# A change to a kernel

A Trainium2 kernel in raw Bass for eight cores. Each change is traced through the code before it is run; then its result is given, and at the end why.

## The inputs

From the reference program:

~~~python
D_MODEL = 1024
BATCH = 1
SEQ = 16384
DEPTH = 1
HEAD_DIM = 64
ATT_GROUPS = ((128, 1), (512, 4), (2048, 16))
HEADS_PER_GROUP = 4
N_ATT_HEADS = HEADS_PER_GROUP * len(ATT_GROUPS)
ATT_WIDTH = N_ATT_HEADS * HEAD_DIM
ATT_MERGED = HEADS_PER_GROUP * HEAD_DIM
BLK = 128
POOL_WINDOWS = (2, 4, 8, 16)
POOL_GROUP_WIDTH = 3 * D_MODEL // 16
POOL_WIDTH = POOL_GROUP_WIDTH * len(POOL_WINDOWS)
D_FF = 4 * D_MODEL
N_IN = 3 * ATT_WIDTH + POOL_WIDTH + 2 * D_MODEL
NORM_EPS = 1e-6
ALIBI_MAX_BIAS = 8.0
def setup_inputs(seed: int = 0) -> dict:
    key = jax.random.key(seed)
    ks = jax.random.split(key, 12)
    f32 = jnp.float32
    def nrm(k, shape, fan_in):
        return jax.random.normal(k, shape, f32) * (fan_in ** -0.5)
    def gain(k, shape):
        return 1.0 + 0.02 * jax.random.normal(k, shape, f32)
    return {
        "x": jax.random.normal(ks[0], (BATCH, SEQ, D_MODEL), f32),
        "norm_mix_g": gain(ks[1], (DEPTH, D_MODEL)),
        "w_in": nrm(ks[2], (DEPTH, D_MODEL, N_IN), D_MODEL),
        "w_att_out": nrm(ks[3], (DEPTH, ATT_MERGED, D_MODEL), ATT_MERGED),
        "w_pool_grp": nrm(ks[4], (DEPTH, len(POOL_WINDOWS), POOL_GROUP_WIDTH, POOL_GROUP_WIDTH),
                          POOL_GROUP_WIDTH),
        "pool_scale": 1.0 + 0.1 * jax.random.normal(ks[5], (DEPTH, POOL_WIDTH), f32),
        "w_pool_out": nrm(ks[6], (DEPTH, POOL_WIDTH, D_MODEL), POOL_WIDTH),
        "w_out": nrm(ks[7], (DEPTH, D_MODEL, D_MODEL), D_MODEL),
        "norm_mlp_g": gain(ks[8], (DEPTH, D_MODEL)),
        "w_mlp_in": nrm(ks[9], (DEPTH, D_MODEL, D_FF), D_MODEL),
        "w_mlp_out": nrm(ks[10], (DEPTH, D_FF, D_MODEL), D_FF),
        "norm_final_g": gain(ks[11], (D_MODEL,)),
    }
~~~

## The kernel

This version passes the check below. Parts that the changes do not touch are left out, as marked.

~~~python
from contextlib import ExitStack
import numpy as np
import concourse.bass as bass
import concourse.mybir as mybir
from concourse.bass_utils import run_bass_kernel_spmd
F32 = mybir.dt.float32
BF16 = mybir.dt.bfloat16
ALU = mybir.AluOpType
AF = mybir.ActivationFunctionType
NCORES = 8
TOK = 2048
KB = 1024
# ... lines 13 to 23 stand in the diff
AHEAD_SQ = 4
ALLB = (0, 1, 2, 3, 4, 5, 6, 7)
# ... lines 26 to 33 stand in the diff
    def __init__(self):
        self.fills = [0] * 8
        self.turn = {}
        self.at = {}
        self.by = {}
    def take(self, key, pool, by):
        i = self.turn.get(pool, 0)
        self.turn[pool] = i + 1
        b = pool[i % len(pool)]
        self.fills[b] += 1
        self.at[key] = (b, self.fills[b])
        self.by[key] = by
def blocks(gi):
# ... lines 47 to 53 stand in the diff
STAT_OF = {i: n for n, (lo, hi) in enumerate(X_STATS) for i in range(lo, hi)}
def chain_shape(key):
    kind = key[0]
    if kind in ("k", "q"):
        return 8, 512
    if kind == "tr":
# ... lines 60 to 71 left out
CH_PARTS = ([(0, 0, 0, 128)], [(0, 128, 0, 64), (1, 0, 64, 64)], [(1, 64, 0, 128)],
            [(2, 0, 0, 128)], [(2, 128, 0, 64), (3, 0, 64, 64)], [(3, 64, 0, 128)])
def maps(gi):
# ... lines 75 to 92 stand in the diff
        n = first + int((i - lo + 1) * step) - at
        out += [("tr", i)] + chains[at:at + 1] + [("hk", i)] + chains[at + 1:at + n]
# ... lines 95 to 124 stand in the diff
    d, nb = DIL[gi], blocks(gi)
    def part(r, j):
        lo, hi = max(j, 1), min(j + 1, nb)
        return r, j, lo, hi - lo + 1
# ... lines 129 to 136 left out
    if gi == 1:
        return [(2 * u + 1, [2 * u, 2 * u + 1]) for u in range(8)]
    return [(9 * p + 2 * q + 2, [9 * p + 2 * q + i for i in range(3)]) for p in range(2) for q in range(4)]
# ... lines 140 to 147 stand in the diff
        if (rr, jj) == (r, j):
            return o, lo
        o += 128 * n
    return None
def columns(gi, tile):
    return 128 * sum(n for _, _, _, n in TILES[gi][tile][1])
# ... lines 154 to 157 left out
    for key in BESIDE[gi]:
        n, w = chain_shape(key)
        at = 0
# ... lines 161 to 169 left out
def units_in(gi, slot):
    return [u for u, (last, _) in enumerate(UNITS[gi]) if last + LAG == slot]
def ended_in(gi, slot):
    return [key for key, _, end in PIECES[gi][slot] if end == chain_shape(key)[0]]
def out_tiles(gi, u):
    return [("pv", gi, u, 0)] if gi == 2 else [("pv", gi, u, hh) for hh in range(2)]
def plan_banks():
# ... lines 177 to 188 stand in the diff
                        by = "dve"
                    elif key[0] == "hk":
# ... lines 191 to 201 stand in the diff
                B.take((what, j, T), ALLB, "act" if what in ("ga", "gp") else "dve")
    for s in range(16):
        for half in range(2):
            B.take(("wo", s, half), ALLB, "dve")
# ... lines 206 to 219 left out
def build():
# ... lines 221 to 234 left out
    pscale_d = dram("pscale", [96, 8])
# ... lines 236 to 242 left out
    with es:
        arena = es.enter_context(nc.sbuf_tensor("arena", [128, ARENA_KB * 256], F32))
        psf = [es.enter_context(nc.psum_tensor("psf%d" % i, [128, 512], F32)) for i in range(8)]
        def V(off_kb, nbytes, dt=F32, pat=None, **kw):
            off = int(off_kb * KB)
            assert off % 4 == 0 and nbytes % 4 == 0 and off + nbytes <= ARENA_KB * KB, (off, nbytes)
            a = arena[:, off // 4:(off + nbytes) // 4]
            if dt == BF16:
                a = a.bitcast(BF16)
            if pat:
                a = a.rearrange(pat, **kw)
            return a
# ... lines 255 to 258 left out
        pscale = small[:, 8:16]
        ss, rs, rstd = small[:, 16:53], small[:, 53:90], small[:, 90:127]
        ss2, ms2, r2 = small[:, 128:144], small[:, 144:160], small[:, 160:176]
        ss3, rs3, rstd3 = small[:, 176:192], small[:, 192:208], small[:, 208:224]
        uThl = V(53.25, 2 * KB, BF16, "p (k t) -> p k t", k=8)
# ... lines 264 to 302 stand in the diff
        H_AT = [176, 180, 189, 193, 197, 201] + list(range(56, 96, 4))
        hbuf = [V(o, 4 * KB) for o in H_AT]
        gmlp_b, gfin_b = V(136, 4 * KB), V(140, 4 * KB)
        hb = [V(128 + 2 * i, 2 * KB, BF16) for i in range(3)]
        junk_c = V(134, 2 * KB, BF16)
# ... lines 308 to 315 left out
        w_att_v = w_att.rearrange("(k p) n -> p k n", p=128)
# ... lines 317 to 321 left out
        B = plan_banks()
        at, by = B.at, B.by
        def sem(name):
            return es.enter_context(nc.semaphore(name))
        ps_full = [sem("ps_full%d" % i) for i in range(8)]
        ps_done = [sem("ps_done%d" % i) for i in range(8)]
        x_in = [sem("x_in%d" % i) for i in range(NX)]
        xh_in = [sem("xh_in%d" % i) for i in range(NXH)]
        h_in = [sem("h_in%d" % i) for i in range(16)]
        w_ready = [sem("w_ready%d" % i) for i in range(NSLOT)]
        d_ready = [[sem("d%d_ready%d" % (what + 1, i)) for i in range(3)] for what in range(2)]
        ident_in, hone_in, gmix_in, pscale_in = sem("ident_in"), sem("hone_in"), sem("gmix_in"), sem("pscale_in")
        btab_in = {gi: sem("btab_in%d" % gi) for gi in (2, 1, 0)}
        ptab_in, grp_in, wat_in, wo_in = sem("ptab_in"), sem("grp_in"), sem("wat_in"), sem("wo_in")
# ... lines 336 to 342 stand in the diff
        def loaded(e, name):
            i = W_ORDER.index(name)
            e.wait_ge(w_ready[i % NSLOT], 16 * (i // NSLOT + 1))
        def d_loaded(e, fg, what):
            e.wait_ge(d_ready[what][fg % 3], 16 * (fg // 3 + 1))
        def full(e, key):
            b, n = at[key]
            e.wait_ge(ps_full[b], n)
            return psf[b]
        def emptied(e, keys):
            last = {}
            for key in keys:
                b, n = at[key]
                last[b] = max(n, last.get(b, 0))
            for b, n in sorted(last.items()):
                e.wait_ge(ps_done[b], n)
        def claim(e, key):
            b, n = at[key]
            if n > 1:
                e.wait_ge(ps_done[b], n - 1)
# ... lines 363 to 370 left out
        def x_loaded(e, i):
            if i <= 16:
                e.wait_ge(x_in[i % NX], 16 * (i // NX + 1))
            else:
                e.wait_ge(xh_in[(i - 17) % NXH], 16 * ((i - 17) // NXH + 1))
        def key_tokens(gi, n):
            d = DIL[gi]
            t0 = (n // d - 1) * 128 * d + n % d
# ... lines 379 to 404 left out
        def pe_program(pe):
# ... lines 406 to 409 left out
            def chain(key, first, end):
# ... lines 411 to 414 left out
                ps = claim(pe, key) if first == 0 else psf[at[key][0]]
# ... lines 416 to 444 left out
                elif kind == "pz":
                    _, cb, b0, _ = key
# ... lines 447 to 459 left out
                elif kind == "wc":
# ... lines 461 to 463 left out
                    for i in range(first, end):
                        g, c0, row, rows = CH_PARTS[m][i // 2]
# ... lines 466 to 470 left out
                else:
                    _, ch, q0 = key
                    cb = ch // 2
# ... lines 474 to 476 left out
                    for i in range(first, end):
                        q, part = divmod(i, len(CH_PARTS[ch]))
                        bl = 1 + q0 * 4 + q
                        g, _, row, rows = CH_PARTS[ch][part]
# ... lines 481 to 494 left out
                    inst.then_inc(ps_full[at[key][0]], 1)
            pe.wait_ge(ident_in, 16)
            for key in INPUT:
# ... lines 498 to 504 stand in the diff
                    o = (r * blocks(gi) + m - 1) * 128
                    return slice(o, o + 128 * n)
                def product(key, h, tile, r, j, m, o, n, start, stop):
                    c, lo = part_at(gi, tile, r, j)
                    c += 128 * (m - lo)
# ... lines 510 to 512 left out
                for slot in range(SLOTS[gi]):
                    if slot < len(TILES[gi]):
                        p, parts = TILES[gi][slot]
                        made(made_of(gi, slot))
                        ps = [claim(pe, ("s", gi, slot, hh)) for hh in range(2)]
                        o = 0
                        for i, (r, j, m, n) in enumerate(parts):
                            for hh in range(2):
                                rows = slice(64 * hh, 64 * hh + 64)
# ... lines 522 to 525 left out
                            o += 128 * n
                    for key, first, end in PIECES[gi][slot]:
                        chain(key, first, end)
# ... lines 529 to 537 stand in the diff
                        if gi == 2:
                            m, p = divmod(u, 2)
                            for hh in range(2):
# ... lines 541 to 558 left out
            pe.wait_ge(wat_in, 16)
            for j in range(8):
                jp = j // 2
# ... lines 562 to 566 left out
                for T in range(4):
# ... lines 568 to 570 left out
                    if j == 0 and T == 0:
                        pe.wait_ge(at_done, 16)
# ... lines 573 to 610 left out
        def targets(key):
# ... lines 612 to 631 left out
            if kind == "v":
                _, gi, n0, n1 = key
                b0 = v_block(gi, n0 % DIL[gi], n0 // DIL[gi])
                dst = Vb[gi][:, b0:b0 + n1 - n0, :].rearrange("p b (c x) -> p (b c) x", c=2)
                dst = dst.rearrange("p b (a n) -> p b a n", n=64)[:, :, 0:3:2, :]
                return [(dst, lambda ps: ps[:, :].rearrange("p (b a n) -> p b a n", a=2, n=64))]
            if kind == "pz":
                _, cb, b0, b1 = key
# ... lines 640 to 644 left out
            if kind == "pool":
                _, ch, q0 = key
                return [(pooled[:, ch, q0 * 512:(q0 + 1) * 512], w512)]
            if kind == "tr":
# ... lines 649 to 667 stand in the diff
                if key[0] == "gt":
                    act.wait_ge(pscale_in, 16)
                    for i in range(4):
                        g, kc = 2 * key[1] + i // 2, i % 2
                        inst = act.activation(out=grpT[0:96, g, kc, :], in_=ps[:, :].bitcast(BF16)[0:96, i * 192:(i + 1) * 192],
                                              func=AF.Copy, scale=pscale[0:96, 2 * g + kc:2 * g + kc + 1])
                else:
                    for dst, cut in targets(key):
                        if key[0] == "q":
                            inst = act.activation(out=dst, in_=cut(ps), func=AF.Copy, scale=0.125)
                        else:
                            inst = act.activation(out=dst, in_=cut(ps), func=AF.Copy)
                inst.then_inc(ps_done[at[key][0]], 1)
            def square(i):
                x_loaded(act, i)
                if i:
                    act.wait_ge(squared, i)
                act.activation(out=junk_a, in_=xs(i), func=AF.Square, accum_out=ss[:, i:i + 1]).then_inc(squared, 1)
                n = STAT_OF[i]
                lo, hi = X_STATS[n]
                if i == hi - 1:
                    if i == 0:
                        act.wait_ge(eps_set, 1)
                    act.wait_ge(squared, i + 1)
                    act.activation(out=rs[:, lo:hi], in_=ss[:, lo:hi], func=AF.Ln, scale=1.0 / 1024.0, bias=eps_c).then_inc(logged, 1)
                    act.wait_ge(logged, n + 1)
                    act.activation(out=rstd[:, lo:hi], in_=rs[:, lo:hi], func=AF.Exp, scale=-0.5).then_inc(rstd_done, 1)
            for i in range(AHEAD_SQ):
                square(i)
            for key in INPUT:
                if key[0] == "tr":
                    if key[1] + AHEAD_SQ < 17:
# ... lines 700 to 731 stand in the diff
                    for key in ended_in(gi, slot):
                        if by[key] == "act":
                            chain_out(key)
                        if key[0] == "tr" and key[1] + 2 < 37:
                            square(key[1] + 2)
# ... lines 737 to 748 stand in the diff
                    j2, T2 = divmod(it - 2, 4)
                    emptied(act, [("at", j2, T2), ("po", j2, T2)])
                for i, what in enumerate(("ga", "gp")):
                    key = (what, j, T)
                    act.activation(out=sg[it % 2][i], in_=w512(full(act, key)), func=AF.Sigmoid).then_inc(ps_done[at[key][0]], 1)
            def turned_out(s):
                key = ("mtr", s)
                act.activation(out=mT[:, 0:8, s * 128:(s + 1) * 128],
                               in_=full(act, key)[:, :].bitcast(BF16)[:, 0:1024].rearrange("p (c t) -> p c t", c=8),
                               func=AF.Copy).then_inc(ps_done[at[key][0]], 1)
            for s in range(16):
# ... lines 760 to 764 left out
                act.activation(out=junk_c, in_=hbuf[s], func=AF.Square, accum_out=ss2[:, s:s + 1]).then_inc(squared2, 1)
            turned_out(14)
            turned_out(15)
            no = 0
            for fg in range(NFG):
                for a in range(4):
                    for b in range(4):
                        key = ("hid", fg, b, a) if fg == 0 else ("hid", fg, a, b)
                        ps = full(act, key)
                        if no >= 2:
                            emptied(act, [hid_order[no - 2]])
                        act.activation(out=rtmp[no % 2], in_=w512(ps), func=AF.Relu).then_inc(relu_done, 1)
                        no += 1
            for s in range(16):
# ... lines 779 to 783 left out
                act.activation(out=junk_c, in_=hbuf[s], func=AF.Square, accum_out=ss3[:, s:s + 1]).then_inc(squared3, 1)
# ... lines 785 to 788 left out
        def dve_program(dve):
            def chain_out(key):
                ps = full(dve, key)
                if key[0] == "gt":
                    dve.wait_ge(pscale_in, 16)
# ... lines 794 to 805 left out
                inst.then_inc(ps_done[at[key][0]], 1)
            def normed(i):
# ... lines 808 to 814 left out
                dve.scalar_tensor_tensor(out=xn(i), in0=xs(i), scalar=rstd[:, i:i + 1], in1=gmix_b,
                                         op0=ALU.mult, op1=ALU.mult).then_inc(xn_done, 1)
# ... lines 817 to 819 left out
                normed(i)
            for key in INPUT:
                if by[key] == "dve":
# ... lines 823 to 850 stand in the diff
                    for key in ended_in(gi, slot):
                        if by[key] == "dve":
                            chain_out(key)
# ... lines 854 to 872 stand in the diff
                s = sg[it % 2]
                if it >= 2:
                    dve.wait_ge(merged_done, it - 1)
                for i, (gate, what) in enumerate((("ga", "at"), ("gp", "po"))):
                    key = (what, j, T)
                    emptied(dve, [(gate, j, T)])
                    dve.tensor_tensor(out=s[2 + i], in0=w512(full(dve, key)), in1=s[i], op=ALU.mult).then_inc(ps_done[at[key][0]], 1)
                emptied(dve, [("at", j, T), ("po", j, T)])
                dve.tensor_tensor(out=mergedT[:, j, T * 512:(T + 1) * 512], in0=s[2], in1=s[3], op=ALU.add).then_inc(merged_done, 1)
            dve.wait_ge(gmlp_in, 16)
            for s in range(16):
                dve.wait_ge(h_in[s], 16)
                for half in range(2):
                    key = ("wo", s, half)
                    hs = slice(half * 512, (half + 1) * 512)
                    dve.tensor_tensor(out=hbuf[s][:, hs], in0=w512(full(dve, key)), in1=hbuf[s][:, hs],
                                      op=ALU.add).then_inc(ps_done[at[key][0]], 1)
# ... lines 890 to 892 left out
                dve.tensor_tensor(out=hb[s % 3], in0=hbuf[s], in1=gmlp_b, op=ALU.mult).then_inc(hb_done, 1)
            dve.wait_ge(squared2, 16)
            dve.tensor_scalar(out=ms2, in0=ss2, scalar1=1.0 / 1024.0, scalar2=1e-6, op0=ALU.mult, op1=ALU.add).then_inc(ms_done, 1)
            dve.wait_ge(ms_done, 1)
            dve.reciprocal(out=r2, in_=ms2).then_inc(r2_done, 1)
            no = 0
            for fg in range(-1, NFG):
                if fg + 1 < NFG:
                    for a in range(4):
                        for b in range(4):
                            fc, T = (b, a) if fg == -1 else (a, b)
                            key = ("hid", fg + 1, fc, T)
                            ps = full(dve, key)
                            dve.wait_ge(relu_done, no + 1)
                            dve.scalar_tensor_tensor(out=hidT[(fg + 1) % 2][:, fc, T * 512:(T + 1) * 512], in0=w512(ps), scalar=0.0,
                                                     in1=rtmp[no % 2], op0=ALU.max, op1=ALU.mult).then_inc(ps_done[at[key][0]], 1)
                            no += 1
                if 0 <= fg and fg != NFG - 2:
                    if fg == 0:
                        dve.wait_ge(r2_done, 1)
                    for s in range(16):
                        for half in range(2):
# ... lines 915 to 917 left out
                            emptied(dve, [before])
                            dve.scalar_tensor_tensor(out=hbuf[s][:, hs], in0=w512(full(dve, key)), scalar=r2[:, s:s + 1],
                                                     in1=hbuf[s][:, hs], op0=ALU.mult, op1=ALU.add).then_inc(ps_done[at[key][0]], 1)
# ... lines 921 to 932 stand in the diff
            dve.wait_ge(rooted3, s + 1)
            dve.reciprocal(out=rstd3[:, s:s + 1], in_=rs3[:, s:s + 1]).then_inc(inverted3, 1)
            dve.wait_ge(inverted3, s + 1)
            dve.scalar_tensor_tensor(out=hbuf[s], in0=hbuf[s], scalar=rstd3[:, s:s + 1], in1=gfin_b,
                                     op0=ALU.mult, op1=ALU.mult).then_inc(scaled, 1)
        def pool_program(pool):
            one2 = float(np.frombuffer(np.uint32(0x3F803F80).tobytes(), dtype=np.float32)[0])
            def weights(i):
                name = W_ORDER[i]
                if i >= NSLOT:
                    full(pool, W_LAST[W_ORDER[i - NSLOT]])
                if name[:2] == "po":
                    g = int(name[2])
                    pool.dma_start(out=w_at[name][0:96], in_=w_po_v[:, g]).then_inc(w_ready[i % NSLOT], 16)
                    return
                if name[:2] == "pz":
                    col = 2304 + 256 * int(name[2])
                elif name[0] == "g":
                    col = (3072 if name[:2] == "ga" else 4096) + 256 * int(name[2])
                else:
# ... lines 953 to 996 stand in the diff
                w1, w2 = w_d(fg)
                if fg == 0:
                    full(pool, ("gp", 5, 3))
                    full(pool, ("ga", 5, 3))
                elif fg < 3:
# ... lines 1002 to 1014 left out
        def sp_program(sp):
            def load_x(i):
                if i <= 16:
                    if i >= NX:
                        sp.wait_ge(xn_done, i - NX + 1)
                    arrived = x_in[i % NX]
                else:
                    if i >= 17 + NXH:
                        sp.wait_ge(xn_done, i - NXH + 1)
                    arrived = xh_in[(i - 17) % NXH]
                gi, r = X_TILES[i]
                if gi == "main":
                    rows = slice(2048 + r * 128, 2048 + (r + 1) * 128)
                else:
                    rows = slice(2048 - 128 * DIL[gi] + r, 2048, DIL[gi])
                sp.dma_start(out=xs(i), in_=xh[rows, :]).then_inc(arrived, 16)
            def load_btab(gi):
                sp.dma_start(out=btab[gi], in_=btab_d[:, gi * 1024:(gi + 1) * 1024].rearrange("p (h q) -> p h q", h=4)
                             ).then_inc(btab_in[gi], 16)
# ... lines 1034 to 1054 stand in the diff
            sp.dma_start(out=gmlp_b, in_=gmlp_d).then_inc(gmlp_in, 16)
            sp.dma_start(out=gfin_b, in_=gfin_d).then_inc(gfin_in, 16)
            for T in range(4):
                full(sp, ("po", 7, T))
            sp.wait_ge(merged_done, 32)
            for s in range(6, 16):
                sp.dma_start(out=hbuf[s], in_=xh[2048 + s * 128:2048 + (s + 1) * 128, :]).then_inc(h_in[s], 16)
            for s in range(16):
                sp.wait_ge(scaled, s + 1)
                sp.dma_start(out=y[s * 128:(s + 1) * 128, :], in_=hbuf[s]).then_inc(y_out, 16)
            sp.wait_ge(y_out, 16 * 16)
# ... lines 1066 to 1136 left out
~~~

## The check

Each version is built for the chip and then run in the instruction-level simulator with its race detector on. The run must end, and the outputs must be finite and agree with the reference within bounds. A version can fail by a data race, a semaphore race, a deadlock, NaN or inf, wrong values, a read of memory that it has not written, or a refusal by the build. The simulator fills memory that was never written with NaN and refuses most reads of bytes that still belong to an earlier tile.

## Change 1, to the kernel above

~~~diff
--- before.py
+++ after.py
@@ -13,11 +13,11 @@
 ARENA_KB = 207
 NEG = -30000.0
 DIL = (1, 4, 16)
+ORDER = (0, 2, 1)
 NFG = 8
 NX, NXH = 6, 2
 NXN, NXNH = 4, 2
 NUH = 2
-NST = 2
 NPT = 8
 LAG = 1
 AHEAD_STT = 3
@@ -26,8 +26,8 @@
 DENSEB = (5, 6, 7)
 SB = (0, 1, 2)
 PVB = (3, 4)
-W_ORDER = (["k0", "q0", "v0", "k1", "v1", "q1", "k2", "v2", "q2", "pz0", "pz1", "pz2"]
-           + ["po%d" % g for g in range(4)] + [w + str(jp) for jp in range(4) for w in ("ga", "gp")])
+W_ORDER = (["k0", "q0", "v0", "k2", "v2", "q2", "k1", "v1", "q1", "pz0"]
+           + ["po%d" % g for g in range(4)] + ["pz1", "pz2"] + [w + str(jp) for jp in range(4) for w in ("ga", "gp")])
 W_COL = {"q": 0, "k": 768, "v": 1536}
 NSLOT = 5
 class Banks:
@@ -47,7 +47,7 @@
     return 16 // DIL[gi]
 def v_pairs(gi, lo, hi):
     return [("v", gi, n, min(n + 2, hi)) for n in range(lo, hi, 2)]
-X_TILES = [("main", s) for s in range(16)] + [(gi, r) for gi in (0, 1, 2) for r in range(DIL[gi])]
+X_TILES = [("main", s) for s in range(16)] + [(gi, r) for gi in ORDER for r in range(DIL[gi])]
 N_MAIN = 16
 HALO = {t: i for i, t in enumerate(X_TILES)}
 X_STATS = [(0, 1), (1, 2), (2, 3), (3, 4)] + [(i, i + 2) for i in range(4, 16, 2)] + [(i, i + 1) for i in range(16, 37)]
@@ -75,18 +75,21 @@
     return ([("k", gi, c, T) for T in range(4) for c in range(2)] + v_pairs(gi, DIL[gi], 16 + DIL[gi])
             + [("q", gi, c, T) for c in range(2) for T in range(4)])
 def input_order():
-    out = [("tr", i) for i in range(4)]
-    for T in range(4):
-        chains = [("k", 0, 0, T), ("k", 0, 1, T), ("q", 0, 0, T), ("q", 0, 1, T)] + v_pairs(0, 4 * T + 1, 4 * T + 5)
-        for s, chain in enumerate(chains):
-            out.append(chain)
-            if s < 4 and T < 3:
-                out.append(("tr", 4 * T + 4 + s))
-            if T == 3 and s == 0:
-                out.append(("tr", 16))
-            if T == 3 and s == 2:
-                out.append(("hk", 16))
-    return out
+    def kq(w, T):
+        return [(w, 0, 0, T), (w, 0, 1, T)]
+    def v(T):
+        return v_pairs(0, 4 * T + 1, 4 * T + 5)
+    def tr(lo, hi):
+        return [("tr", i) for i in range(lo, hi)]
+    def beside(chains, tiles):
+        out = []
+        for i, chain in enumerate(chains):
+            out += [chain] + tiles[i:i + 1]
+        return out
+    return (tr(0, 4) + kq("k", 0) + tr(4, 8) + kq("k", 1)
+            + beside(kq("q", 0) + kq("q", 1) + v(0) + v(1), tr(8, 12))
+            + beside(kq("k", 2) + kq("q", 2) + v(2), tr(12, 16))
+            + beside(kq("k", 3) + kq("q", 3) + v(3), [("tr", 16)])[:4] + kq("q", 3)[1:] + [("hk", 16)] + v(3))
 def with_halo(chains, first, lo, hi, step):
     out, at = chains[:first], first
     for i in range(lo, hi):
@@ -95,30 +98,39 @@
         at += n
     return out + chains[at:]
 def pooling_maps():
-    def pz(cb):
-        return [("pz", cb, b, min(b + 2, 17)) for b in range(0, 17, 2)]
-    def means(cb):
-        return [("pool", ch, q0) for q0 in range(4) for ch in (2 * cb, 2 * cb + 1)]
     wc = [("wc", m, half) for m in range(6) for half in range(2)]
-    out = pz(0) + [("gt", 0), ("gt", 1)] + means(0) + pz(1)
-    last = means(1) + pz(2)
-    for i, key in enumerate(last):
-        out.append(key)
-        if i >= 4 and i - 4 < 12:
-            out.append(wc[i - 4])
-    return out + means(2)
-BESIDE = {0: with_halo(maps(1), 4, 17, 21, 4), 1: with_halo(maps(2), 1, 21, 37, 1.375), 2: pooling_maps()}
+    out, left = [], []
+    for cb in range(3):
+        pz = [("pz", cb, b, min(b + 2, 17)) for b in range(0, 17, 2)]
+        means = [("pool", ch, q0) for q0 in range(4) for ch in (2 * cb, 2 * cb + 1)]
+        for i, key in enumerate(pz):
+            out.append(key)
+            if cb == 0:
+                if i == 2:
+                    out += [("gt", 0), ("gt", 1)]
+                if i >= 4:
+                    out += wc[i - 4:i - 3]
+            elif 1 <= i <= 2:
+                out += left[i - 1:i] + wc[4 + i:5 + i] if cb == 1 else left[i - 1:i]
+            elif cb == 1:
+                out += wc[4 + i:5 + i]
+            if i >= 3:
+                out.append(means[i - 3])
+        left = means[6:]
+    return out + left
+BESIDE = {0: with_halo(maps(2), 5, 17, 27, 1.8), 2: with_halo(with_halo(maps(1), 1, 27, 33, 2), 19, 33, 37, 3), 1: pooling_maps()}
 W_OF = {"pz": lambda key: ["pz%d" % key[1]], "k": lambda key: ["k%d" % key[1]], "q": lambda key: ["q%d" % key[1]],
         "v": lambda key: ["v%d" % key[1]], "hk": lambda key: [w + str(X_TILES[key[1]][0]) for w in "kv"]}
 INPUT = input_order()
 W_LAST = {}
-for key in INPUT + BESIDE[0] + BESIDE[1] + BESIDE[2]:
+for key in INPUT + [key for gi in ORDER for key in BESIDE[gi]]:
     if key[0] in W_OF:
         for name in W_OF[key[0]](key):
             W_LAST[name] = key
 for g in range(4):
     W_LAST["po%d" % g] = ("wc", 2 if g < 2 else 5, 1)
 W_LAST["po0"], W_LAST["po2"] = ("wc", 1, 1), ("wc", 4, 1)
+assert len(set(BESIDE[1])) == 27 + 2 + 12 + 24
 for jp in range(4):
     W_LAST["ga%d" % jp], W_LAST["gp%d" % jp] = ("ga", 2 * jp + 1, 3), ("gp", 2 * jp + 1, 3)
 def score_tiles(gi):
@@ -140,8 +152,7 @@
 TILES = {gi: score_tiles(gi) for gi in (0, 1, 2)}
 UNITS = {gi: product_units(gi) for gi in (0, 1, 2)}
 SLOTS = {gi: len(TILES[gi]) + LAG for gi in (0, 1, 2)}
-FIRST = {0: 0, 1: len(TILES[0]), 2: len(TILES[0]) + len(TILES[1])}
-SLOT0 = {0: 0, 1: SLOTS[0], 2: SLOTS[0] + SLOTS[1]}
+FIRST = {gi: sum(len(TILES[g]) for g in ORDER[:ORDER.index(gi)]) for gi in ORDER}
 def part_at(gi, tile, r, j):
     o = 0
     for rr, jj, lo, n in TILES[gi][tile][1]:
@@ -177,12 +188,12 @@
     B = Banks()
     for key in INPUT:
         B.take(key, ALLB, "dve" if key[0] in ("tr", "v") else "act")
-    for gi in (0, 1, 2):
+    for gi in ORDER:
         n = 0
         for slot in range(SLOTS[gi]):
             if slot < len(TILES[gi]):
                 for hh in range(2):
-                    B.take(("s", gi, slot, hh), SB, "dve")
+                    B.take(("s", gi, slot, hh), SB, "act")
             for key, first, _ in PIECES[gi][slot]:
                 if first == 0:
                     if key[0] == "tr":
@@ -191,11 +202,11 @@
                         by = "act"
                     else:
                         n += 1
-                        by = ("dve" if n % 4 == 0 else "act") if gi == 1 else ("act" if n % 2 else "dve")
+                        by = ("dve" if n % 4 == 0 else "act") if gi == 2 else ("act" if n % 2 else "dve")
                     B.take(key, DENSEB, by)
             for u in units_in(gi, slot):
                 for key in out_tiles(gi, u):
-                    B.take(key, PVB, "act" if gi == 0 else "dve")
+                    B.take(key, PVB, "act" if gi == 0 and key[3] == 0 else "dve")
     for j in range(8):
         for T in range(4):
             for what in ("ga", "gp", "at", "po"):
@@ -264,39 +275,38 @@
         def ring(i, pat="p (k n) -> p k n", **kw):
             return V(32 + 4 * (i % NSLOT), 4 * KB, BF16, pat, **kw)
         w_at = {name: ring(i, k=2 if name[:2] == "po" else 8) for i, name in enumerate(W_ORDER)}
-        gmix_b = V(124, 4 * KB)
-        junk_a = V(98, 2 * KB, BF16)
-        uT_halo = [V(o, 2 * KB, BF16, "p (k t) -> p k t", k=8) for o in (191, 205)]
+        gmix_b = V(127, 4 * KB)
+        junk_a = V(124, 2 * KB, BF16)
+        uT_halo = [V(o, 2 * KB, BF16, "p (k t) -> p k t", k=8) for o in (193, 195)]
         def xs(i):
-            return V(144 + 4 * (i % NX), 4 * KB) if i <= 16 else V(64 + 4 * ((i - 17) % NXH), 4 * KB)
+            return V(144 + 4 * (i % NX), 4 * KB) if i <= 16 else V(184 + 4 * ((i - 17) % NXH), 4 * KB)
         def xn(i):
-            return V(168 + 2 * (i % NXN), 2 * KB, BF16) if i <= 16 else V((96, 142)[(i - 17) % NXNH], 2 * KB, BF16)
+            return V(168 + 2 * (i % NXN), 2 * KB, BF16) if i <= 16 else V((110, 205)[(i - 17) % NXNH], 2 * KB, BF16)
         def turned_in(i):
             if i < 16:
                 return uT[:, 0:8, i * 128:(i + 1) * 128]
             return uThl if i == 16 else uT_halo[(i - 17) % NUH]
-        q_at, k_at, v_at = {0: 72, 1: 56, 2: 88}, {0: 80, 1: 128, 2: 72}, {0: 100, 1: 176, 2: 100}
+        q_at, k_at, v_at = {0: 112, 1: 136, 2: 176}, {0: 135, 1: 80, 2: 94}, {0: 80, 1: 112, 2: 56}
         n_blk = {gi: (blocks(gi) + 1) * DIL[gi] for gi in (0, 1, 2)}
         Q = {gi: V(q_at[gi], 8 * KB, BF16, "p (c t) -> p c t", c=2) for gi in q_at}
         KT = {gi: V(k_at[gi], 512 * n_blk[gi], BF16, "p (r c j t) -> p r c j t", c=2, j=blocks(gi) + 1, t=128) for gi in k_at}
         Vb = {gi: V(v_at[gi], 768 * n_blk[gi], BF16, "p (b n) -> p b n", n=384) for gi in v_at}
         V_COL = (0, 64, 192, 256)
         def v_block(gi, r, j):
-            return (r // 8) * 16 + j * 8 + r % 8 if gi == 2 else j * DIL[gi] + r
-        sT = [V(193 + 2 * i, 2 * KB) for i in range(NST)]
+            return j * DIL[gi] + r
         pTl = [V(197 + i, KB, BF16) for i in range(NPT)]
         acc = V(144, 32 * KB, F32, "p (h t) -> p h t", h=4)
-        btab = {gi: V((113, 138, 124)[gi], 4 * KB, F32, "p (h q) -> p h q", h=4) for gi in (0, 1, 2)}
-        lnd, rcp = V(96, 2 * KB), V(98, 2 * KB)
+        btab = {gi: V((120, 90, 131)[gi], 4 * KB, F32, "p (h q) -> p h q", h=4) for gi in (0, 1, 2)}
+        lnd, rcp = V(188.5, 2 * KB), V(190.5, 2 * KB)
         aT = V(128, 8 * KB, BF16, "p (c t) -> p c t", c=2)
         pzk = V(176, 17 * 512, BF16, "p (b n) -> p b n", n=256)
-        grp = V(136, 3 * KB, BF16, "p (g k n) -> p g k n", g=4, k=2)
-        grpT = V(139, 3 * KB, BF16, "p (g k n) -> p g k n", g=4, k=2)
+        grp = V(94, 3 * KB, BF16, "p (g k n) -> p g k n", g=4, k=2)
+        grpT = V(97, 3 * KB, BF16, "p (g k n) -> p g k n", g=4, k=2)
         ptab = V(205, 2 * KB, BF16, "p (g r t) -> p g r t", g=4, r=2)
-        ptab0 = V(142, 1 * KB, BF16, "p (g t) -> p g t", g=4)
+        ptab0 = V(127, 1 * KB, BF16, "p (g t) -> p g t", g=4)
         Wc = V(100, 12 * KB, BF16, "p (m n) -> p m n", m=6)
         pooled = V(56, 24 * KB, BF16, "p (m t) -> p m t", m=6)
-        wat = V(185, 4 * KB, BF16, "p (k n) -> p k n", k=2)
+        wat = V(184.5, 4 * KB, BF16, "p (k n) -> p k n", k=2)
         mergedT = V(144, 32 * KB, BF16, "p (k t) -> p k t", k=8)
         sg = [[V(80 + 2 * (4 * i + j), 2 * KB) for j in range(4)] for i in range(2)]
         wo = V(112, 16 * KB, BF16, "p (k n) -> p k n", k=8)
@@ -336,7 +346,7 @@
         gmlp_in, gfin_in = sem("gmlp_in"), sem("gfin_in")
         eps_set, ones_set = sem("eps_set"), sem("ones_set")
         squared, logged, rstd_done, xn_done = sem("squared"), sem("logged"), sem("rstd_done"), sem("xn_done")
-        pt_done, ln_done, rcp_done, at_done = sem("pt_done"), sem("ln_done"), sem("rcp_done"), sem("at_done")
+        biased, ln_done, rcp_done, at_done = sem("biased"), sem("ln_done"), sem("rcp_done"), sem("at_done")
         merged_done, hb_done, squared2, ms_done, r2_done = sem("merged_done"), sem("hb_done"), sem("squared2"), sem("ms_done"), sem("r2_done")
         relu_done, squared3, rooted3, inverted3, scaled, y_out = (sem("relu_done"), sem("squared3"), sem("rooted3"),
                                                                   sem("inverted3"), sem("scaled"), sem("y_out"))
@@ -498,7 +508,7 @@
                 if key[0] in ("k", "q"):
                     made([("tr", 4 * key[3] + s) for s in range(4)])
                 chain(key, 0, chain_shape(key)[0])
-            for gi in (0, 1, 2):
+            for gi in ORDER:
                 K, Vg = KT[gi], Vb[gi]
                 t0 = 2 * FIRST[gi]
                 def columns_of(r, m, n):
@@ -529,9 +539,9 @@
                     for u in units_in(gi, slot):
                         last, tiles = UNITS[gi][u]
                         if u == 0:
-                            pe.wait_ge(ones_set, 2 * gi + 2)
+                            pe.wait_ge(ones_set, 2 * ORDER.index(gi) + 2)
                         made(values_of(gi, u))
-                        pe.wait_ge(pt_done, t0 + 2 * last + 2)
+                        emptied(pe, [("s", gi, t, hh) for t in tiles for hh in range(2)])
                         keys = out_tiles(gi, u)
                         for key in keys:
                             claim(pe, key)
@@ -649,19 +659,21 @@
                 return [(turned_in(key[1]), lambda ps: ps[:, :].bitcast(BF16)[:, 0:1024].rearrange("p (c t) -> p c t", c=8))]
             raise ValueError(key)
         def stage_begins(e, gi):
-            if gi:
-                for key in out_tiles(gi - 1, len(UNITS[gi - 1]) - 1):
+            if gi != ORDER[0]:
+                g = ORDER[ORDER.index(gi) - 1]
+                for key in out_tiles(g, len(UNITS[g]) - 1):
                     full(e, key)
-                emptied(e, [("s", gi - 1, len(TILES[gi - 1]) - 1, hh) for hh in range(2)])
+                emptied(e, [("s", g, len(TILES[g]) - 1, hh) for hh in range(2)])
         def last_reader(no):
-            gi = max(g for g in (0, 1, 2) if 2 * FIRST[g] <= no)
+            gi = [g for g in ORDER if 2 * FIRST[g] <= no][-1]
             slot, hh = divmod(no - 2 * FIRST[gi], 2)
             u = max(u for u, (_, tiles) in enumerate(UNITS[gi]) if slot in tiles)
             return out_tiles(gi, u)[0 if gi == 2 else hh]
-        def acc_of(m):
-            return acc.rearrange("p h (i r) -> p h r i", r=16)[:, :, 2 * m:2 * m + 2, :]
-        def by_two(t):
-            return t.rearrange("p (h r i) -> p h r i", h=2, r=2)
+        def class_of(t, gi, r):
+            d = DIL[gi]
+            return t[..., r:r + (2048 // d - 1) * d + 1:d]
+        def two_classes(t, m):
+            return t.rearrange("p h (i r) -> p h r i", r=16)[:, :, 2 * m:2 * m + 2, :]
         def act_program(act):
             def chain_out(key):
                 ps = full(act, key)
@@ -700,32 +712,35 @@
                         square(key[1] + AHEAD_SQ)
                 elif by[key] == "act":
                     chain_out(key)
-            def reciprocal_of(m):
-                emptied(act, out_tiles(2, 2 * m + 1))
+            def reciprocal_of(u):
+                r, p = divmod(u, 2)
+                emptied(act, out_tiles(1, u))
                 for hh, den in enumerate((slice(64, 128), slice(0, 64))):
-                    n = 2 * m + hh
-                    if m:
+                    n = 2 * u + hh
+                    if u:
                         act.wait_ge(rcp_done, n - 1)
-                    act.activation(out=by_two(lnd)[den], in_=acc_of(m)[den, hh:4:2], func=AF.Ln).then_inc(ln_done, 1)
+                    act.activation(out=lnd[den, :], in_=class_of(acc[den, 2 * p + hh, :], 1, r), func=AF.Ln).then_inc(ln_done, 1)
                 for hh, den in enumerate((slice(64, 128), slice(0, 64))):
-                    n = 2 * m + hh
+                    n = 2 * u + hh
                     num = slice(64 * hh, 64 * hh + 64)
                     act.wait_ge(ln_done, n + 1)
-                    if m:
+                    if u:
                         act.wait_ge(at_done, n - 1)
                     act.activation(out=rcp[num, :], in_=lnd[den, :], func=AF.Exp, scale=-1.0).then_inc(rcp_done, 1)
             act.wait_ge(xn_done, 17)
-            for gi in (0, 1, 2):
+            for gi in ORDER:
                 t0 = 2 * FIRST[gi]
                 stage_begins(act, gi)
                 for slot in range(SLOTS[gi]):
                     for hh in range(2 if slot < len(TILES[gi]) else 0):
                         no = t0 + 2 * slot + hh
                         n = columns(gi, slot)
-                        emptied(act, [("s", gi, slot, hh)])
+                        key = ("s", gi, slot, hh)
                         if no >= NPT:
                             full(act, last_reader(no - NPT))
-                        act.activation(out=pTl[no % NPT][:, 0:n], in_=sT[no % NST][:, 0:n], func=AF.Exp).then_inc(pt_done, 1)
+                        act.wait_ge(biased, no + 1)
+                        act.activation(out=pTl[no % NPT][:, 0:n], in_=psf[at[key][0]][:, 0:n],
+                                       func=AF.Exp).then_inc(ps_done[at[key][0]], 1)
                     if gi == 0 and slot == 0:
                         square(17)
                         square(18)
@@ -737,12 +752,11 @@
                     for u in units_in(gi, slot):
                         if gi == 0:
                             p, q4 = divmod(u, 4)
-                            for hh in range(2):
-                                key = ("pv", 0, u, hh)
-                                act.activation(out=acc[:, 2 * p + hh, q4 * 512:(q4 + 1) * 512], in_=full(act, key)[:, :],
-                                               func=AF.Copy).then_inc(ps_done[at[key][0]], 1)
-                        if gi == 2 and u % 2:
-                            reciprocal_of(u // 2)
+                            key = ("pv", 0, u, 0)
+                            act.activation(out=acc[:, 2 * p, q4 * 512:(q4 + 1) * 512], in_=full(act, key)[:, :],
+                                           func=AF.Copy).then_inc(ps_done[at[key][0]], 1)
+                        if gi == 1:
+                            reciprocal_of(u)
             for it in range(32):
                 j, T = divmod(it, 4)
                 if it >= 2:
@@ -823,28 +837,24 @@
                     chain_out(key)
                 if key[0] == "tr" and key[1] + AHEAD_STT < 17:
                     normed(key[1] + AHEAD_STT)
-            for gi in (0, 1, 2):
+            for gi in ORDER:
                 t0 = 2 * FIRST[gi]
                 stage_begins(dve, gi)
                 dve.wait_ge(btab_in[gi], 16)
                 for slot in range(SLOTS[gi]):
                     for hh in range(2 if slot < len(TILES[gi]) else 0):
                         p, parts = TILES[gi][slot]
-                        no = t0 + 2 * slot + hh
-                        key = ("s", gi, slot, hh)
-                        ps = full(dve, key)
-                        if no >= NST:
-                            dve.wait_ge(pt_done, no - NST + 1)
+                        ps = full(dve, ("s", gi, slot, hh))
                         tab = btab[gi][:, 2 * p + hh, :]
-                        to = sT[no % NST]
                         if columns(gi, slot) == 512:
-                            dve.tensor_tensor(out=to.rearrange("p (a n) -> p a n", a=2), in0=ps[:, :].rearrange("p (a n) -> p a n", a=2),
-                                              in1=tab.unsqueeze(1).broadcast_to([128, 2, 256]), op=ALU.add).then_inc(ps_done[at[key][0]], 1)
+                            halves = ps[:, :].rearrange("p (a n) -> p a n", a=2)
+                            dve.tensor_tensor(out=halves, in0=halves, in1=tab.unsqueeze(1).broadcast_to([128, 2, 256]),
+                                              op=ALU.add).then_inc(biased, 1)
                         elif columns(gi, slot) == 384:
-                            dve.tensor_tensor(out=to[:, 0:128], in0=ps[:, 0:128], in1=tab[:, 128:256], op=ALU.add)
-                            dve.tensor_tensor(out=to[:, 128:384], in0=ps[:, 128:384], in1=tab, op=ALU.add).then_inc(ps_done[at[key][0]], 1)
+                            dve.tensor_tensor(out=ps[:, 0:128], in0=ps[:, 0:128], in1=tab[:, 128:256], op=ALU.add)
+                            dve.tensor_tensor(out=ps[:, 128:384], in0=ps[:, 128:384], in1=tab, op=ALU.add).then_inc(biased, 1)
                         else:
-                            dve.tensor_tensor(out=to[:, 0:128], in0=ps[:, 0:128], in1=tab[:, 0:128], op=ALU.add).then_inc(ps_done[at[key][0]], 1)
+                            dve.tensor_tensor(out=ps[:, 0:128], in0=ps[:, 0:128], in1=tab[:, 0:128], op=ALU.add).then_inc(biased, 1)
                     if gi == 0 and slot == 0:
                         normed(17)
                         normed(18)
@@ -854,19 +864,25 @@
                         if key[0] == "tr" and key[1] + 2 < 37:
                             normed(key[1] + 2)
                     for u in units_in(gi, slot):
-                        if gi == 1:
+                        if gi == 0:
+                            p, q4 = divmod(u, 4)
+                            key = ("pv", 0, u, 1)
+                            dve.tensor_copy(out=acc[:, 2 * p + 1, q4 * 512:(q4 + 1) * 512],
+                                            in_=full(dve, key)[:, :]).then_inc(ps_done[at[key][0]], 1)
+                        elif gi == 2:
+                            m, p = divmod(u, 2)
+                            key = ("pv", 2, u, 0)
+                            dst = two_classes(acc, m)[:, 2 * p:2 * p + 2]
+                            dve.tensor_tensor(out=dst, in0=full(dve, key)[:, 0:512].rearrange("p (h r i) -> p h r i", h=2, r=2),
+                                              in1=dst, op=ALU.add).then_inc(ps_done[at[key][0]], 1)
+                        else:
                             r, p = divmod(u, 2)
                             for hh in range(2):
                                 key = ("pv", 1, u, hh)
-                                dst = acc[:, 2 * p + hh, r:r + 511 * 4 + 1:4]
+                                dst = class_of(acc[:, 2 * p + hh, :], 1, r)
                                 dve.tensor_tensor(out=dst, in0=full(dve, key)[:, 0:512], in1=dst, op=ALU.add).then_inc(ps_done[at[key][0]], 1)
-                        if gi == 2:
-                            m, p = divmod(u, 2)
-                            key = ("pv", 2, u, 0)
-                            dst = acc_of(m)[:, 2 * p:2 * p + 2]
-                            dve.tensor_tensor(out=dst, in0=by_two(full(dve, key)[:, 0:512]), in1=dst, op=ALU.add).then_inc(ps_done[at[key][0]], 1)
-                            if p and m:
-                                quotients(dve, m - 1)
+                            if u:
+                                quotients(dve, u - 1)
             quotients(dve, 7)
             for it in range(32):
                 j, T = divmod(it, 4)
@@ -921,12 +937,13 @@
                         if fg == NFG - 1 and s:
                             final(dve, s - 1)
             final(dve, 15)
-        def quotients(dve, m):
+        def quotients(dve, u):
+            r, p = divmod(u, 2)
             for hh in range(2):
                 rows = slice(64 * hh, 64 * hh + 64)
-                dst = aT.rearrange("p c (i r) -> p c r i", r=16)[rows, :, 2 * m:2 * m + 2, :]
-                dve.wait_ge(rcp_done, 2 * m + hh + 1)
-                dve.tensor_tensor(out=dst, in0=acc_of(m)[rows, hh:4:2], in1=by_two(rcp)[rows], op=ALU.mult).then_inc(at_done, 1)
+                dve.wait_ge(rcp_done, 2 * u + hh + 1)
+                dve.tensor_tensor(out=class_of(aT[rows, p, :], 1, r), in0=class_of(acc[rows, 2 * p + hh, :], 1, r), in1=rcp[rows, :],
+                                  op=ALU.mult).then_inc(at_done, 1)
         def final(dve, s):
             if s == 0:
                 dve.wait_ge(gfin_in, 16)
@@ -953,44 +970,50 @@
                     col = W_COL[name[0]] + 256 * int(name[1])
                 pool.dma_start(out=w_at[name], in_=w_in_v[:, :, col:col + 256]).then_inc(w_ready[i % NSLOT], 16)
             def set_ones(gi):
-                if gi:
-                    pool.wait_ge(ones_set, 2 * gi)
+                n = ORDER.index(gi)
+                if n:
+                    pool.wait_ge(ones_set, 2 * n)
                 words = V(v_at[gi], 768 * n_blk[gi], F32, "p (b c x) -> p b c x", c=2, x=96)
                 pool.memset(words.rearrange("p b c x -> p (b c) x")[:, :, 32:64], one2).then_inc(ones_set, 1)
-                pool.wait_ge(ones_set, 2 * gi + 1)
-                if gi == 2:
-                    ones = Vb[2].rearrange("p (f j r) n -> p f j r n", f=2, j=2)[:, :, 0, :, :]
-                    ones = ones.rearrange("p f r (c x) -> p f (r c) x", c=2)[:, :, :, 64:128]
-                else:
-                    ones = Vb[gi][:, 0:DIL[gi], :].rearrange("p b (c x) -> p (b c) x", c=2)[:, :, 64:128]
+                pool.wait_ge(ones_set, 2 * n + 1)
+                ones = Vb[gi][:, 0:DIL[gi], :].rearrange("p b (c x) -> p (b c) x", c=2)[:, :, 64:128]
                 pool.tensor_scalar(out=ones, in0=ones, scalar1=hone, scalar2=None, op0=ALU.mult).then_inc(ones_set, 1)
+            def group_done(gi):
+                for hh in range(2):
+                    emptied(pool, [("s", gi, len(TILES[gi]) - 1, hh)])
+                for key in out_tiles(gi, len(UNITS[gi]) - 1):
+                    full(pool, key)
             pool.dma_start(out=ident_b, in_=ident_d).then_inc(ident_in, 16)
-            for i in range(3):
-                weights(i)
+            weights(0)
+            pool.wait_ge(xn_done, 4)
+            weights(1)
+            weights(2)
             pool.wait_ge(hone_in, 16)
             set_ones(0)
+            set_ones(2)
+            full(pool, ("tr", 12))
+            for i in range(3, 5):
+                weights(i)
+            full(pool, ("hk", 18))
+            weights(5)
+            full(pool, ("hk", 22))
+            for i in range(6, 8):
+                weights(i)
+            group_done(0)
             set_ones(1)
-            full(pool, ("tr", 10))
-            for i in range(3, 8):
+            for i in range(8, 13):
                 weights(i)
-            full(pool, ("pv", 0, 7, 0))
-            full(pool, ("pv", 0, 7, 1))
-            emptied(pool, [("s", 0, len(TILES[0]) - 1, hh) for hh in range(2)])
-            set_ones(2)
-            weights(8)
-            weights(9)
-            full(pool, ("pv", 1, 7, 0))
-            full(pool, ("pv", 1, 7, 1))
-            emptied(pool, [("s", 1, len(TILES[1]) - 1, hh) for hh in range(2)])
+            group_done(2)
+            pool.wait_ge(xn_done, 37)
+            full(pool, ("hk", 36))
             pool.dma_start(out=grp[0:96], in_=w_grp_v).then_inc(grp_in, 16)
+            weights(13)
             pool.dma_start(out=ptab, in_=ptab_d.rearrange("p (g r t) -> p g r t", g=4, r=2)).then_inc(ptab_in, 16)
             pool.dma_start(out=ptab0, in_=ptab0_d.rearrange("p (g t) -> p g t", g=4)).then_inc(ptab_in, 16)
-            for i in range(10, 12):
+            pool.dma_start(out=wat, in_=w_att_v).then_inc(wat_in, 16)
+            for i in range(14, len(W_ORDER)):
                 weights(i)
-            pool.dma_start(out=wat, in_=w_att_v).then_inc(wat_in, 16)
-            for i in range(12, len(W_ORDER)):
-                weights(i)
-                if W_ORDER[i] == "gp0":
+                if W_ORDER[i] == "gp1":
                     pool.wait_ge(at_done, 16)
                     pool.dma_start(out=wo, in_=w_out_v).then_inc(wo_in, 16)
             for fg in range(NFG):
@@ -1034,21 +1057,23 @@
             load_x(0)
             load_x(1)
             sp.dma_start(out=gmix_b, in_=gmix_d).then_inc(gmix_in, 16)
-            for i in range(2, 5):
-                load_x(i)
+            load_x(2)
+            load_x(3)
             sp.dma_start(out=hone, in_=hone_d).then_inc(hone_in, 16)
-            for i in range(5, 17):
+            for i in range(4, 19):
                 load_x(i)
             load_btab(0)
-            for i in range(17, 19):
+            load_btab(2)
+            sp.dma_start(out=pscale[0:96, :], in_=pscale_d).then_inc(pscale_in, 16)
+            for i in range(19, 29):
                 load_x(i)
+            for key in out_tiles(0, 7):
+                full(sp, key)
             load_btab(1)
-            sp.dma_start(out=pscale[0:96, :], in_=pscale_d).then_inc(pscale_in, 16)
-            for i in range(19, 37):
+            for i in range(29, 37):
                 load_x(i)
-            sp.wait_ge(xn_done, 37)
-            load_btab(2)
-            for key in [("pool", ch, 3) for ch in range(6)] + [("pv", 2, 15, 0)] + [("wc", m, 1) for m in range(6)]:
+            sp.wait_ge(at_done, 16)
+            for key in [("pool", ch, 3) for ch in range(6)] + [("wc", m, 1) for m in range(6)] + [("ga", 1, 0)]:
                 full(sp, key)
             for s in range(6):
                 sp.dma_start(out=hbuf[s], in_=xh[2048 + s * 128:2048 + (s + 1) * 128, :]).then_inc(h_in[s], 16)
~~~

### Trace

1. The hunks in order:
 - Constants: `ORDER = (0, 2, 1)`; NST goes; W_ORDER is permuted.
 - Order of work: halo tiles follow ORDER (16 is group 0, 17-32 group 2, 33-36 group 1). `input_order`, `pooling_maps` and `BESIDE` are rewritten. FIRST follows ORDER.
 - Banks: `s` is released by ACT, `pv` of group 0 by both engines.
 - Memory: many arena offsets move; sT goes.
 - Semaphores: `biased` replaces `pt_done`; PE waits on `emptied` of the scores.
 - ACT: reciprocals per group 1 unit; Exp reads PSUM.
 - DVE: the bias is added in place in PSUM; accumulation order is 0, 2, 1; quotients are per unit.
 - Pool and SP: `group_done`, `set_ones` and the loads move.

2. Scores. DVE waits `full`, adds into `ps`, and increments `biased`. ACT waits `biased, no + 1`, reads the bank and increments `ps_done`. A 384-column tile takes two DVE writes, with only the second incrementing; the first is earlier on the same strict FIFO engine and touches disjoint columns. The operands are one PSUM input, one SBUF table and an fp32 PSUM output, which is legal: the Trainium skill's PSUM page allows VectorE one PSUM tensor input and 4-byte writes. PE reads pTl after `emptied(pe, [("s", ...)])`, which ACT's Exp raises. Closed.

3. acc. Group 0 has ACT write heads 0 and 2, and DVE heads 1 and 3. Does DVE's group 2 add see ACT's copies? `pv(2,0)` reuses PVB bank 3, so PE's `claim` waits for ACT's release of `pv(0,7,0)`; DVE then waits `full`. That chain closes it.

4. Arena map in KiB, with n_blk = 17, 20, 32 for groups 0, 1, 2.
 - Group 0: Q 112-120, K 135-143.5, V 80-92.75, table 120-124.
 - Group 2: Q 176-184, K 94-110, V 56-80, table 131-135.
 - Group 1: Q 136-144, K 80-90, V 112-127 (20 × 768 = 15360 bytes), table 90-94.
 - Halo work: `junk_a` 124-126, gmix 127-131, xs 184-192, xn 110-112 and 205-207, uT_halo 193-197.

5. K1 and Q1 lie over V0 and K0. `stage_begins` waits for `out_tiles(0, 7)` on `full` before ACT or DVE writes them. `load_btab(1)` over V0 waits on the same keys in SP. Both close.

6. V1 (112-127) also covers `junk_a` (124-126). Are all squares finished before V1 is touched? BESIDE[0] holds `tr` 17 to 26, so stage 0 squares reach 28 through `square(key[1] + 2)`. BESIDE[2] holds `tr` 27 to 36, so squares 29 to 36 run in stage 2. Each writes `out=junk_a`, 1024 bf16 = 2 KiB per partition.

7. Pool runs `group_done(0)` then `set_ones(1)`. Its memset fills words 32 to 63 of every 96 over the whole of V1. The bytes 124-126 KiB are V1 offsets 12288 to 14336, that is blocks 16, 17 and part of 18, so ones columns lie inside junk_a.

8. Is square(29) ordered with that memset? ACT passes `stage_begins(act, 2)`, which waits on PE and on ACT's own score releases. Square 29 then follows `tr` 27, with `x_loaded(29)` and `squared, 29`. SP's `load_x(29)` waits for `full` of group 0's last products and for `xn_done`. The k1 weights are issued by Pool before `group_done(0)`, so that wait orders nothing after it. PE's first group 2 product waits `ones_set, 4`, met by `set_ones(2)`, long before. `set_ones(1)` raises 5 and 6, awaited by PE only in stage 1. In the other direction, `group_done(0)` does not wait for square 29. Nothing orders the two writes: a Pool/ACT write-write race, independent of timing.

9. The order inside BESIDE[2]. The inner `with_halo(maps(1), 1, 27, 33, 2)` gives one chain and then four entries per tile: `tr`, chain, `hk`, chain. Tile 31 occupies indices 17-20 and tile 32 indices 21-24. The outer call cuts at 19, so `tr 33` goes in after index 18, before `tr 32` at 21. The sequence is tr 31, tr 33, tr 32.

10. ACT after `tr 31` has done squares 0 to 33, so `squared` is 34. After `tr 33` it calls `square(35)`, which does `act.wait_ge(squared, 35)`. Only square increments it, on this same queue, and square 34 is called after `tr 32`. ACT therefore stops for ever. This comes later than squares 29 to 33.

11. `pooling_maps`. cb = 0, i = 8 adds `wc[4]`; cb = 1, i = 0 takes `elif cb == 1` and adds `wc[4:5]` again. The assertion uses `set`, so 66 entries count as 65. In the bank plan the two takes are three DENSEB takes apart (wc, pool, pz, wc), hence the same bank with counts n and n+1. The first chain claims with the overwritten n+1 and waits for a release that its own fill must precede. That is another hang, in stage 1.

12. The rest in brief. `input_order` for T = 3 gives k, tr 16, k, q, q, hk 16, v, all present once. Weight loads 5 to 7 reuse slots whose last users have already been issued. lnd and rcp lie over halo xs, used only in stage 1. No earlier fault appears in these.

13. Three faults stand. The junk_a/V1 race is met first: Pool's memset and square 29 both happen at the opening of stage 2 under any schedule. The ACT stall at square 35 follows several halo tiles later, and the wc hang after that. With the race detector on during the run, the forecast is a data race; a deadlock is the runner-up, should the stop be reported in its place.

Verdict before the run: it fails with a data race (chance of passing: 2 in 100).

### Result

The version failed with a data race.

~~~text
RaceCondition: Single-core race (core 0)
WRITE(arena) without proper synchronization with prior op WRITE(arena) which is Pool instruction #18, but this WRITE is only synchronized with Pool instructions through #11.
Prior Instruction I-11463 :  PL Memset out=[dt.float32@arena_set+28704:[[52992, 128], [96, 40], [1, 32]]] mode=Const constant=1065369472  update:S[ones_set]++1
Current Instruction I-7930 : ACT Activation out=[dt.bfloat16@arena_set+63488:[[105984, 128], [1, 1024]], dt.float32@arena_set+13421:[[52992, 128], [1, 1]]] in=[dt.float32@arena_set+47104:[[52992, 128], [1, 1024]], 0, 1, 0] func=ActivationFunctionType.Square  update:S[squared]++1
~~~

## Trying a fix

Step 8 found it. Prior Pool #18 starts at float 28704, 112.125 KiB: set_ones(1). Current ACT starts at bf16 63488, 124 KiB: junk_a. Halo squares need ordered scratch; their own xn slots supply it once tr i - 2 is read. Steps 9 to 11 are repaired too.

~~~diff
--- before.py
+++ after.py
@@ -109,6 +109,6 @@
                 if i == 2:
                     out += [("gt", 0), ("gt", 1)]
-                if i >= 4:
-                    out += wc[i - 4:i - 3]
+                if i >= 5:
+                    out += wc[i - 5:i - 4]
             elif 1 <= i <= 2:
                 out += left[i - 1:i] + wc[4 + i:5 + i] if cb == 1 else left[i - 1:i]
@@ -119,5 +119,5 @@
         left = means[6:]
     return out + left
-BESIDE = {0: with_halo(maps(2), 5, 17, 27, 1.8), 2: with_halo(with_halo(maps(1), 1, 27, 33, 2), 19, 33, 37, 3), 1: pooling_maps()}
+BESIDE = {0: with_halo(maps(2), 5, 17, 27, 1.8), 2: with_halo(with_halo(maps(1), 1, 27, 33, 2), 25, 33, 37, 3), 1: pooling_maps()}
 W_OF = {"pz": lambda key: ["pz%d" % key[1]], "k": lambda key: ["k%d" % key[1]], "q": lambda key: ["q%d" % key[1]],
         "v": lambda key: ["v%d" % key[1]], "hk": lambda key: [w + str(X_TILES[key[1]][0]) for w in "kv"]}
@@ -695,5 +695,7 @@
                 if i:
                     act.wait_ge(squared, i)
-                act.activation(out=junk_a, in_=xs(i), func=AF.Square, accum_out=ss[:, i:i + 1]).then_inc(squared, 1)
+                if i >= 19:
+                    full(act, ("tr", i - 2))
+                act.activation(out=junk_a if i < 17 else xn(i), in_=xs(i), func=AF.Square, accum_out=ss[:, i:i + 1]).then_inc(squared, 1)
                 n = STAT_OF[i]
                 lo, hi = X_STATS[n]
~~~

Halo squares leave V1 alone; each writes its xn slot after PE's read of tr i - 2 and before DVE's normed, likely held by rstd_done. The cut at 25 puts tile 32 before 33; wc runs 0 to 3, then 4 to 11, once each. The main risk is an unprinted wait of the pz copies, if there is one: if it asks for all means of the previous cb, stage 1 can stop, since two means now follow the next pz chains. Chance of passing: 60 in 100.

The patched version passed the check.

The run bears out the patch as a whole: it cures the race, and the stops of steps 9 to 11 do not appear; no hunk was tested alone, and the patched version was not run on a chip. The forecast's "each" is too wide: squares 17 and 18, under `if i >= 19`, wait for no transpose, as their slots have no earlier tile. Its `rstd_done` and pz remarks guess at left-out lines; the feared stop did not come. Given up is ACT's freedom to square before tile i - 2 is transposed. The `set` assertion still lets a duplicate key through.

## Why change 1 failed

The rule behind the message is that writes of two engines to the same bytes need a synchronizing chain from one to the other, even where one is scratch that nobody reads. In the earlier kernel `junk_a` (98–100) lay outside every V buffer: V0 and V2 start at 100, V1 at 176.

A chip would give no protection: the Trainium skill's overview says engines run unsynchronized, and by the code any square that lands after the memset overwrites ones columns. By step 10 this version would stall before stage 1 reads them, so the race would cost wrong values only once that stall is mended.

The trace in hindsight. The forecast was right. Steps 6 to 8 decided it and hold. The recounts hold as well: V1 offsets 12288–14336, `squared` 34 before `square(35)`, 66 entries against 65. The stall of step 10 and the duplicate `wc[4]` of step 11 follow from printed code but were not run by themselves. The patched version has neither: its outer cut at 25 falls just after tile 32's entries (1 + 6 × 4 = 25), and `if i >= 5` with `wc[i - 5:i - 4]` takes 0 to 3 in cb 0, so each entry is taken once. Step 12 closes the remaining places with few quoted lines; the passing run supports it in the simulator only.

To carry over. When an arena is repacked and stages are reordered, check scratch outputs that nobody reads against every new tenant of their bytes, up to the scratch's last write, and look for a chain of waits that orders each pair in one direction or the other.
